# A change to a kernel

A Trainium2 kernel in Tile for eight cores. Each change is traced through the code before it is run; then its result is given, and at the end why.

## The inputs

From the reference program:

~~~python
D_MODEL = 1024
BATCH = 1
SEQ = 256
DEPTH = 2
CTX_LEN = 256
GRID_W = 64
N_MOD = 9
D_FF = 2816
NORM_EPS = 1e-6
RWKV_HEAD = 64
D_RWKV = 3 * D_MODEL // 4
RWKV_HEADS = D_RWKV // RWKV_HEAD
DECAY_RANK = 64
ICLR_RANK = 64
GATE_RANK = 128
DECAY_SCALE = 0.606531
GN_EPS = 64e-5
D_FOURIER = D_MODEL // 4
FOURIER_GROUPS = 4
FOURIER_GROUP = D_FOURIER // FOURIER_GROUPS
D_A_IN = 3 * D_RWKV + DECAY_RANK + ICLR_RANK + GATE_RANK
D_EVEN_IN = D_A_IN + D_FOURIER
D_MIX_EVEN = D_RWKV + D_FOURIER
D_CONV = 3 * D_MODEL // 4
CONV_WIDTH = 31
POOL_WIDTHS = (2, 4, 8, 16)
D_POOL = D_MODEL // 4
POOL_GROUP = D_POOL // len(POOL_WIDTHS)
D_ODD_IN = 2 * D_CONV + D_POOL
D_MIX_ODD = D_CONV + D_POOL
kernel_name = 'hybrid_rwkv7_fnet_conformer_pool_dit'
~~~

The reference program's inputs, by name, type and shape, before any split over the cores:

~~~text
x: bfloat16 [1, 256, 1024]
c: bfloat16 [1, 1024]
ctx: bfloat16 [1, 256, 1024]
c_ctx: bfloat16 [1024]
ada_w: bfloat16 [2, 1024, 9216]
ada_b: bfloat16 [2, 9216]
norm_g: bfloat16 [2, 3, 1024]
ffn1_w_gu: bfloat16 [2, 1024, 5632]
ffn1_w_down: bfloat16 [2, 2816, 1024]
ffn2_w_gu: bfloat16 [2, 1024, 5632]
ffn2_w_down: bfloat16 [2, 2816, 1024]
e_w_in: bfloat16 [1, 1024, 2816]
e_mu: bfloat16 [1, 2560]
e_w0: bfloat16 [1, 2, 768]
e_w_up: bfloat16 [1, 2, 64, 768]
e_a0: bfloat16 [1, 2, 768]
e_a_up: bfloat16 [1, 2, 64, 768]
e_g_up: bfloat16 [1, 128, 768]
e_k_k: bfloat16 [1, 768]
e_k_a: bfloat16 [1, 768]
e_r_k: bfloat16 [1, 768]
e_gn_w: bfloat16 [1, 768]
e_gn_b: bfloat16 [1, 768]
e_w_out: bfloat16 [1, 1024, 1024]
o_w_in: bfloat16 [1, 1024, 1792]
o_conv_w: bfloat16 [1, 31, 768]
o_conv_b: bfloat16 [1, 768]
o_cnorm_g: bfloat16 [1, 768]
o_pool_w: bfloat16 [1, 4, 64, 64]
o_pool_scale: bfloat16 [1, 256]
o_w_out: bfloat16 [1, 1024, 1024]
final_g: bfloat16 [1024]
~~~

## The kernel

This version passes the check below. Parts that the changes do not touch are left out, as marked.

~~~python
import numpy as np
import ml_dtypes
import concourse.bass as bass
from concourse import mybir
AX = ("core_a", "core_b", "hbm")
G8 = [list(range(8))]
BF = mybir.dt.bfloat16
F32 = mybir.dt.float32
U16 = mybir.dt.uint16
ALU = mybir.AluOpType
ACT = mybir.ActivationFunctionType
MUL, ADD, SUB, MAX = ALU.mult, ALU.add, ALU.subtract, ALU.max
def input_shard_spec():
    return {
        "x": (None, None, AX),
        "ctx": (None, None, AX),
        "norm_g": (None, None, AX),
        "final_g": (AX,),
        "ffn1_w_down": (None, AX, None),
        "ffn2_w_down": (None, AX, None),
        "o_conv_b": (None, AX),
        "o_conv_w": (None, None, AX),
# ... lines 23 to 30 left out
    def put(name, a):
        off[name] = sum(c.shape[1] for c in cols)
        cols.append(np.asarray(a, np.float32).reshape(128, -1))
# ... lines 34 to 62 left out
def _pool_table():
    out = np.zeros((4, 128, 512), np.float32)
    n = 256
    for gi, w in enumerate((2, 4, 8, 16)):
        m = np.zeros((n, n))
        for t in range(n):
            lo, hi = max(t - w // 2, 0), min(t + (w - 1 - w // 2), n - 1)
            m[lo:hi + 1, t] += 1.0 / (hi - lo + 1)
            m[t, t] -= 1.0
        out[gi] = m.reshape(2, 128, n).transpose(1, 0, 2).reshape(128, 512)
    return out.astype(ml_dtypes.bfloat16)
def _core_table():
    out = np.zeros((8, 128, 2), np.float32)
    out[:6, :, 0] = 1.0
    out[6:, :, 1] = 1.0
    return out
def kernel(tc, ins, outs):
    nc = tc.nc
    V, S, PE, GP = nc.vector, nc.scalar, nc.tensor, nc.gpsimd
# ... lines 82 to 85 left out
    with tc.tile_pool(name="sb", bufs=1) as sb, \
            tc.tile_pool(name="wk", bufs=2) as wk, \
            tc.tile_pool(name="pm", bufs=4, space=bass.MemoryType.PSUM) as pm, \
            tc.tile_pool(name="px", bufs=3, space=bass.MemoryType.PSUM) as px:
        cnt = [0]
        cur = [sb]
        GLOBAL = {"ada", "gu", "dn", "ag262", "ag132", "ag256", "a2a256", "a2a128", "snd256", "snd128", "g", "sg", "u", "act256", "act128", "rb", "dg", "sq", "bb",
                  "h0", "h1", "red", "rs", "pay262", "pay132", "hl", "gb", "xt"}
        slp = [None]
        LATE = {"gg", "bon", "b1", "bg", "gw", "fab", "sgt", "sgb", "yn", "yn2"}
        def T(shape, dt=BF, name="t"):
            cnt[0] += 1
            return cur[0].tile(shape, dt, name="%s_%d" % (name, cnt[0]))
        def W(shape, dt=BF, tag="w", bufs=2, pool=None):
            cnt[0] += 1
            if pool is not None:
                return pool.tile(shape, dt, name="%s_%d" % (tag, cnt[0]), tag=tag, bufs=bufs)
            pool = wk if tag in GLOBAL else slp[0] if tag in LATE else cur[0]
            return pool.tile(shape, dt, name="%s_%d" % (tag, cnt[0]), tag=tag, bufs=bufs)
        def MM():
            cnt[0] += 1
            return pm.tile([128, 512], F32, name="mm_%d" % cnt[0], tag="mm")
        def AU():
            cnt[0] += 1
            return px.tile([128, 512], F32, name="au_%d" % cnt[0], tag="au")
        pid = nc.sync.partition_id()
        hc = pid % 6
        last = {}
        def D(out, in_, after=None):
            i = nc.sync.dma_start(out=out, in_=in_)
            for a in ([] if after is None else [after]):
                tc.add_manual_dep(i.ins, a.ins.name,
                                  mybir.DependencyInfo(mybir.DependencyClass.Sync, mybir.DependencyReason.DATA),
                                  reason="bulk load behind an exchange")
            return i
        cst = T([128, carr.shape[1]], BF, "cst")
        def C(name, n=128):
            return cst[:, coff[name]:coff[name] + n]
# ... lines 124 to 136 left out
        def warm(n, after=None):
            ps = AU()
            for _ in range(n):
                m = PE.matmul(ps[:], lhsT=zt[:], rhs=zt[:].unsqueeze(1).to_broadcast([128, 4, 128]), start=True, stop=True)
                if after is not None:
                    tc.add_manual_dep(m.ins, after.ins.name, mybir.DependencyInfo(mybir.DependencyClass.NoSync, mybir.DependencyReason.DATA),
                                      reason="issue order")
        NV = 80
# ... lines 145 to 147 left out
        def vec(eng, name, src, n=1, p0=0, p1=128, after=None):
            vcol[name] = nv[0]
            i = eng.dma_start(out=vb[p0:p1, nv[0]:nv[0] + n], in_=src, allow_slow_non_contiguous=True)
            if after is not None:
                tc.add_manual_dep(i.ins, after.ins.name,
                                  mybir.DependencyInfo(mybir.DependencyClass.Sync, mybir.DependencyReason.DATA),
                                  reason="small load behind an exchange")
            nv[0] += n
        def col(ap):
            return ap.unsqueeze(1)
        def vv(name, i=0):
            return vf[:, vcol[name] + i:vcol[name] + i + 1]
        vcol["ab0"], vcol["ab1"], vcol["ng"] = 0, 9, 18
        nv[0] = 24
        ada = {}
        def load_ada(l, js, after=None):
            for j in js:
                ada[l, j] = W([128, 8, 128], BF, "ada", 5)
                D(ada[l, j][:], ins["ada_w"][l, :, bass.ds(j * 1024 + pid * 128, 128)].rearrange("(p k) c -> p k c", p=128), after)
# ... lines 167 to 173 left out
        def load_gu(name, l, after=None, w=None, qs=(0, 1)):
            if w is None:
                w = W([128, 8, 704], BF, "gu", 2)
            for q in qs:
                D(w[:, :, q * 352:(q + 1) * 352],
                  ins[name][l, :, bass.ds(q * 2816 + pid * 352, 352)].rearrange("(k p) c -> p k c", p=128), after)
            return w
        def load_dn(name, l, after=None):
            w = W([128, 3, 1024], BF, "dn", 2)
            D(w[:, 0:2, :], ins[name][l, 0:256, :].rearrange("(k p) c -> p k c", p=128), after)
            D(w[0:96, 2, :], ins[name][l, 256:352, :], after)
            return w
        gu0 = load_gu("ffn1_w_gu", 0)
        ow = T([128, 8, 256], BF, "ow")
# ... lines 188 to 192 left out
        mx = tc.alloc_tile_pool(name="mx", bufs=1)
        ewp = tc.alloc_tile_pool(name="ewp", bufs=1)
        ew = ewp.tile([128, 8, 768], BF, name="ew")
        wuw = mx.tile([128, 2, 128], BF, name="wuw")
        wua = mx.tile([128, 2, 128], BF, name="wua")
        gup = mx.tile([128, 128], BF, name="gup")
        ewo = mx.tile([128, 8, 128], BF, name="ewo")
        xww = mx.tile([128, 2, 256], BF, name="xww")
# ... lines 201 to 204 left out
        def load_ew(i, o, after=None):
            D(ew[:, :, 128 * i:128 * (i + 1)], ewin[:, bass.ds(o, 128)].rearrange("(k p) c -> p k c", p=128), after)
        def loads_b(after):
            D(cst[:, 256:], cdram[:, 256:], after)
            load_ada(0, (4, 3), after)
            D(ew[:, :, 384:640], ewin[:, 2304:2560].rearrange("(k p) c -> p k c", p=128), after)
            load_ew(1, hc * 128 + 768, after)
            load_ew(2, hc * 128 + 1536, after)
        def loads_vec(after):
            mu0 = ins["e_mu"][0]
            Q = nc.sync
            vec(Q, "mu_r", mu0[0:2304].rearrange("(j c) -> c j", j=3)[bass.ds(hc * 128, 128), :], 3, after=after)
            vec(Q, "mu_wg", mu0[2304:2560].rearrange("(j p) -> p j", p=128), 2, after=after)
            vec(Q, "a0", ins["e_a0"][0].rearrange("d c -> c d")[bass.ds(hc * 128, 128), :], 2, after=after)
            for nm in ("e_k_k", "e_k_a", "e_r_k", "e_gn_w", "e_gn_b"):
                vec(Q, nm, col(ins[nm][0][bass.ds(hc * 128, 128)]), after=after)
            for d in range(2):
                D(wuw[0:64, d, :], ins["e_w_up"][0, d, :, bass.ds(hc * 128, 128)], after)
                D(wuw[64:65, d, :], ins["e_w0"][0, d:d + 1, bass.ds(hc * 128, 128)], after)
                D(wua[64:128, d, :], ins["e_a_up"][0, d, :, bass.ds(hc * 128, 128)], after)
        def loads_c(after):
            load_ew(0, hc * 128, after)
            D(gup[:], ins["e_g_up"][0, :, bass.ds(hc * 128, 128)], after)
            load_ew(5, 2560 + (pid % 2) * 128, after)
            D(cm[:], mdram[bass.ds(pid, 1), :, :].rearrange("o p c -> p (o c)"), after)
            Q = nc.sync
            vec(Q, "final_g", col(ins["final_g"][:]), after=after)
            vec(Q, "cb", col(ins["o_conv_b"][0]), 1, 0, 96, after=after)
            vec(Q, "cg", col(ins["o_cnorm_g"][0]), 1, 0, 96, after=after)
            vec(Q, "ps", col(ins["o_pool_scale"][0]), 1, 96, 128, after=after)
            vec(Q, "cw", ins["o_conv_w"][0].rearrange("w c -> c w"), 31, 0, 96, after=after)
# ... lines 236 to 244 left out
        def order(inst, after):
            tc.add_manual_dep(inst.ins, after.ins.name,
                              mybir.DependencyInfo(mybir.DependencyClass.NoSync, mybir.DependencyReason.DATA),
                              reason="issue order")
        def do_mod(l, j, after=None):
            ps = AU()
            for k in range(8):
                m = PE.matmul(ps[:, 0:2], lhsT=ada[l, j][:, k, :], rhs=csil[:, k, :], start=(k == 0), stop=(k == 7))
                if after is not None:
                    order(m, after)
            V.tensor_scalar(mod[:, l, j, :], ps[:, 0:2], vv("ab%d" % l, j), None, op0=ADD)
            if j % 3 == 1:
                V.tensor_scalar(gsc[:, l, j // 3, :], mod[:, l, j, :], 1.0, vv("ng", 3 * l + j // 3), op0=ADD, op1=MUL)
            if j % 3 == 2:
                V.tensor_scalar(gate[:, l, j // 3, :], mod[:, l, j, :], 0.5 if j != 5 else 1.0, None, op0=MUL)
        ps = AU()
        PE.matmul(ps[:, 0:24], lhsT=vr[:], rhs=cst[0:24, coff["ident"]:coff["ident"] + 24], start=True, stop=True)
        V.tensor_copy(vf[:, 0:24], ps[:, 0:24])
# ... lines 263 to 265 left out
        for s in (1, 0):
            ps = AU()
            for q in range(2):
                PE.matmul(ps[:, q * 128:(q + 1) * 128], lhsT=xt[s][:, q, :], rhs=C("ident"), start=True, stop=True)
            h[s] = W([128, 256], F32, "h%d" % s, 3 - s)
            V.tensor_copy(h[s][:], ps[:, 0:256])
        NT = {0: 256, 1: 256, 2: 128, 3: 128}
        hcur = {}
        pays = {}
        def hv(s):
            return hcur[s] if s > 0 else h[0][:]
        def stats(src, dst, np_=128, eps=1024e-6 / 8):
            sq = W([128, 256], BF, "sq")
            nt = src.shape[-1]
            if np_ < 128:
                V.memset(sq[:], 0.0)
            S.activation(sq[0:np_, 0:nt], src, ACT.Square)
            ps = AU()
            nq = nt // 128
            for q in range(nq):
                PE.matmul(ps[:, q:q + 1], lhsT=sq[:, q * 128:(q + 1) * 128], rhs=C("ones", 1), start=True, stop=True)
            return V.tensor_scalar(dst, ps[:, 0:nq], eps, None, op0=ADD)
        def allgather(pay, w, stream):
            if w == 256:
                ag = W([128, 8, 262], BF, "ag262", 2)[:, :, 0:256]
            else:
                ag = W([128, 8, w], BF, "ag%d" % w, {262: 2, 132: 3, 130: 2}.get(w, 1))[:]
            with tc.collective(replica_groups=G8, shared_outs=[ag], sems=1, stream=stream) as cc:
                inc = cc.remote_dma_broadcast_einops(ag.bitcast(U16), pay[:].bitcast(U16), remote_sem=cc.sems[0], repeat="R p f -> S p R f")
                last["trig"] = cc.last_trigger
                cc.wait_inc(cc.sems[0], inc, acquire=[ag])
            return ag
        def alltoall(src, stream, nt, after=None):
            if nt == 256:
                ag = W([128, 8, 262], BF, "ag262", 2)[:, :, 0:256]
            else:
                ag = W([128, 8, nt], BF, "a2a%d" % nt, 2)[:]
            with tc.collective(replica_groups=G8, shared_outs=[ag], sems=1, stream=stream) as cc:
                inc = cc.remote_dma_broadcast_einops(ag, src[:], remote_sem=cc.sems[0], rearrange="R p S f -> S p R f")
                last["trig"] = cc.last_trigger
                if after is not None:
                    order(cc.last_trigger, after)
                cc.wait_inc(cc.sems[0], inc, acquire=[ag])
            return ag
        def norm_send(s, l, n):
            nt, ms = NT[s], int(s == 1)
            w = nt + 2 + nt // 64
            pay = W([128, w], BF, "pay%d" % w, 3)
            src = hv(s)
            V.tensor_scalar(pay[:, 0:nt], src, gsc[:, l, n, ms:ms + 1], None, op0=MUL)
            V.tensor_copy(pay[:, nt:nt + 1], mod[:, l, 3 * n, ms:ms + 1])
            V.memset(pay[:, nt + 1:nt + 2], 0.0)
            last["pay%d" % s] = stats(src, pay[:, nt + 2:w].bitcast(F32))
            return allgather(pay, w, "s%d" % s)
        def rstd_tok(st):
            nq = st.shape[-1]
            red = W([128, 2], F32, "red")
            last["red"] = V.reduce_sum(red[:, 0:nq], st.rearrange("p r t -> p t r"), axis=mybir.AxisListType.X)
            rs = W([128, 2], F32, "rs")
            GP.tensor_tensor(rs[:, 0:nq], red[:, 0:nq], nhalf[:, 0:nq], op=ALU.pow)
            return rs
        def rstd_bcast(st, nch):
            nq = st.shape[-1]
            rs = rstd_tok(st)
            hl = W([128, 2, 2], BF, "hl")
            V.tensor_scalar(hl[:, 0, 0:nq], rs[:, 0:nq], float(np.sqrt(nch)), None, op0=MUL)
            V.scalar_tensor_tensor(hl[:, 1, 0:nq], rs[:, 0:nq], float(np.sqrt(nch)), hl[:, 0, 0:nq], op0=MUL, op1=SUB)
            ps = AU()
            for q in range(nq):
                for e in range(2):
                    PE.matmul(ps[:, q * 128:(q + 1) * 128], lhsT=hl[:, e, q:q + 1].to_broadcast([128, 128]), rhs=C("ident"),
                              start=(e == 0), stop=(e == 1))
            rb = W([128, 256], F32, "rb", 3)
            S.copy(rb[:, 0:nq * 128], ps[:, 0:nq * 128])
            return rb
        MT = ((0, 128), (128, 128), (256, 96))
        def ffn(s, l, n, gu, dn, hn, bbs=None, own=True, split=False):
            nt, ms = NT[s], int(s == 1)
            ag = pays[s]
            act = W([128, 3, nt], BF, "act%d" % nt, 2)
            rb = None
            ev = []
            for i, (m0, mn) in enumerate(MT):
                pg = MM()
                pu = MM() if nt == 256 else pg
                uo = 0 if nt == 256 else 256
                nw = nt + 1 if own else nt
                for q, ps, o in ((0, pg, 0), (1, pu, uo)):
                    for k in range(8):
                        last["gu%d" % s] = PE.matmul(ps[0:mn, o:o + nw], lhsT=gu[:, k, q * 352 + m0:q * 352 + m0 + mn], rhs=ag[:, k, 0:nw],
                                                     start=(k == 0), stop=(k == 7))
                ev.append((i, mn, pg, pu, uo))
                if nt == 128 and i == 0:
                    continue
                if rb is None:
                    rb = rstd_bcast(ag[:, :, nt + 2:].bitcast(F32), 1024)
                    last["red%d" % s] = last["red"]
                for i_, mn_, pg_, pu_, uo_ in ev:
                    if own:
                        bb = W([128, 2], F32, "bb", 8)
                        bbs.append(bb)
                        V.tensor_scalar(bb[0:mn_, 0:1], pg_[0:mn_, nt:nt + 1], 1.0, None, op0=MUL)
                        V.tensor_copy(bb[0:mn_, 1:2], pu_[0:mn_, uo_ + nt:uo_ + nt + 1])
                    bb = bbs[i_]
                    g = W([128, 256], F32, "g", 2)[0:mn_, 0:nt]
                    u = W([128, 256], F32, "u", 2)[0:mn_, 0:nt]
                    sg = W([128, 256], F32, "sg", 2)[0:mn_, 0:nt]
                    V.tensor_tensor(g, pg_[0:mn_, 0:nt], rb[0:mn_, 0:nt], op=MUL)
                    V.tensor_tensor(u, pu_[0:mn_, uo_:uo_ + nt], rb[0:mn_, 0:nt], op=MUL)
                    last["silu"] = S.activation(sg, g, ACT.Silu, bias=bb[0:mn_, 0:1])
                    V.scalar_tensor_tensor(act[0:mn_, i_, :], u, bb[0:mn_, 1:2], sg, op0=ADD, op1=MUL)
                ev = []
                if split and i == 1:
                    yield
            yield
            snd = W([128, 8, nt], BF, "snd%d" % nt, 1 if nt == 256 else 2)
            per = 512 // nt
            nb = 8 // per
            def evac(m2, ps):
                dst = snd[:, m2 * per:m2 * per + per, :].rearrange("p a b -> p (a b)")
                if m2 % 2 == 0:
                    S.copy(dst, ps[:])
                else:
                    last["dve"] = last["snd%d" % s] = V.tensor_copy(dst, ps[:])
            def down(ps, m2, e, i):
                m = m2 * per + e
                m0, mn = MT[i]
                last["dn%d" % s] = PE.matmul(ps[:, e * nt:(e + 1) * nt], lhsT=dn[0:mn, i, m * 128:(m + 1) * 128], rhs=act[0:mn, i, :],
                                             start=(i == 0 and (e == 0 or nt == 256)), stop=(i == 2), skip_group_check=(nt == 128))
            if nt == 256:
                for m2 in range(nb):
                    ps = MM()
                    for e in range(per):
                        for i in range(3):
                            down(ps, m2, e, i)
                    evac(m2, ps)
                    if m2 == nb // 2 - 1:
                        yield
            else:
                pss = [MM() for _ in range(nb)]
                for i in range(2):
                    for m2 in range(nb):
                        for e in range(per):
                            down(pss[m2], m2, e, i)
                yield
                for m2 in range(nb):
                    for e in range(per):
                        down(pss[m2], m2, e, 2)
                    evac(m2, pss[m2])
            rc = alltoall(snd, "s%d" % s, nt)
            yield
            ps = AU()
            for k in range(8):
                PE.matmul(ps[:, 0:nt], lhsT=C("ident"), rhs=rc[:, k, :], start=(k == 0), stop=(k == 7))
            o = hn[:] if s < 2 else hn[:, (s - 2) * 128:(s - 1) * 128]
            V.scalar_tensor_tensor(o, ps[:, 0:nt], gate[:, l, n, ms:ms + 1], hcur[s], op0=MUL, op1=ADD)
            hcur[s] = o
            yield
        PEQ = {mybir.EngineType.PE}
        def step(g, k=1):
            for _ in range(k):
                next(g)
        def send(s, l, n):
            pays[s] = norm_send(s, l, n)
        def set_halves():
            hcur[2], hcur[3] = h[0][:, 0:128], h[0][:, 128:256]
        def ffn_chain(stages, mods=(), hook=None, fill=lambda: None):
            set_halves()
            gens = []
            hn = None
            for l, n, gu, dn in stages:
                hn = W([128, 256], F32, "h0", 3)
                bbs = []
                gens.append((ffn(2, l, n, gu, dn, hn, bbs=bbs), ffn(3, l, n, gu, dn, hn, bbs=bbs, own=False)))
            for s in (2, 3):
                send(s, *stages[0][0:2])
            warm(8)
            step(gens[0][0])
            for i, (a, b) in enumerate(gens):
                nxt = i + 1 < len(gens)
                step(a, 2)
                fill()
                step(b)
                if not nxt and hook is not None:
                    hook(last["red3"])
                step(a)
                step(b)
                if nxt:
                    send(2, *stages[i + 1][0:2])
                    fill()
                step(b)
                fill()
                for j in (mods[i] if i < len(mods) else ()):
                    do_mod(*j)
                if nxt:
                    step(gens[i + 1][0])
                step(b)
                if nxt:
                    send(3, *stages[i + 1][0:2])
                    fill()
            h[0] = hn
        def outproj(pay, w, gcol, s, l):
            ag = allgather(pay, 256, "s%d" % s)
            warm(14)
            ps = AU()
            for k in range(8):
                PE.matmul(ps[:, 0:256], lhsT=w[:, k, :], rhs=ag[:, k, :], start=(k == 0), stop=(k == 7))
            hn = W([128, 256], F32, "h%d" % s, 3 - s)
            V.scalar_tensor_tensor(hn[:], ps[:, 0:256], gcol, h[s][:], op0=MUL, op1=ADD)
            h[s] = hn
        half_ka = T([128, 4], F32, "half_ka")
        ha0 = T([128, 2], F32, "ha0")
        mus = T([128, 5, 2], F32, "mus")
        rkb = T([128, 128], BF, "rkb")
        dm = ewp.tile([128, 5, 2, 128], BF, name="dm")
        def mixer_consts():
            order(V.tensor_copy(hm[:], C("hm", 2)), last["pay1"])
            order(V.tensor_copy(vf[:, 24:36], vb[:, 24:36]), last["pay1"])
            V.tensor_scalar(half_ka[:, 0:1], vv("e_k_a"), 0.5, None, op0=MUL)
            V.tensor_scalar(half_ka[:, 1:2], vv("e_k_a"), -0.5, 1.0, op0=MUL, op1=ADD)
            V.tensor_scalar(ha0[:], vf[:, vcol["a0"]:vcol["a0"] + 2], 0.5, None, op0=MUL)
            m5 = vf[:, vcol["mu_r"]:vcol["mu_r"] + 5]
            V.tensor_scalar(mus[:, :, 0], m5, -1.0, 1.0, op0=MUL, op1=ADD)
            V.tensor_scalar(mus[:, :, 1], m5, 0.5, None, op0=MUL)
            V.tensor_scalar(rkb[:], C("blk"), vv("e_r_k"), None, op0=MUL)
            for mi in (3, 1, 2, 0, 4):
                for e in range(2):
                    S.activation(dm[:, mi, e, :], C("ident"), ACT.Copy, scale=mus[:, mi, e:e + 1])
        def proj_mm(ag, w0):
            ps = MM()
            for k in range(8):
                last["proj0"] = PE.matmul(ps[:, 0:257], lhsT=ew[:, k, w0:w0 + 128], rhs=ag[:, k, 0:257], start=(k == 0), stop=(k == 7))
            return ps
        def proj_post(ps, rb, mi, th=None):
            bb = W([128, 1], F32, "zb", 3, pool=ewp)
            V.tensor_copy(bb[:], ps[:, 256:257])
            z = T([128, 256], BF, "z")
            if mi is None:
                t0 = W([128, 256], F32, "zt", 1, pool=ewp)
                V.tensor_tensor(t0[:], ps[:, 0:256], rb[:], op=MUL)
                S.activation(z[:], t0[:], ACT.Identity, bias=bb[:])
                return z
            zp = W([128, 258], BF, "zp", 3, pool=ewp)
            V.tensor_tensor(zp[:, 1:257], ps[:, 0:256], rb[:], op=MUL)
            V.tensor_scalar(zp[:, 0:258:257], ps[:, 256:257].to_broadcast([128, 2]), -1.0, None, op0=MUL)
            p2 = AU()
            PE.matmul(p2[:, 0:256], lhsT=dm[:, mi, 0, :], rhs=zp[:, 1:257], start=True, stop=False)
            PE.matmul(p2[:, 0:256], lhsT=dm[:, mi, 1, :], rhs=zp[:, 0:256], start=False, stop=False)
            PE.matmul(p2[:, 0:256], lhsT=dm[:, mi, 1, :], rhs=zp[:, 2:258], start=False, stop=True)
            if th is not None:
                S.activation(th, p2[0:64, 0:256], ACT.Tanh, bias=bb[0:64])
            S.activation(z[:], p2[:, 0:256], ACT.Identity, bias=bb[:])
            return z
        def proj(ag, rb, w0, mi):
            return proj_post(proj_mm(ag, w0), rb, mi)
        def rsq_heads(sq, scale, lo, tag):
            ps = AU()
            for q in range(2):
                PE.matmul(ps[:, 2 * q:2 * q + 2], lhsT=sq[:, q * 128:(q + 1) * 128], rhs=C("hm", 2), start=True, stop=True)
            t = W([128, 4], F32, tag + "a", 2)
            V.tensor_scalar(t[:], ps[:, 0:4], scale, lo, op0=MUL, op1=(MAX if scale == 1.0 else ADD))
            t2 = W([128, 4], F32, tag + "b", 2)
            GP.tensor_tensor(t2[:], t[:], nhalf[:], op=ALU.pow)
            wx = W([128, 4, 64], BF, tag + "w", 2)
            V.tensor_copy(wx[:], t2[:].unsqueeze(2).to_broadcast([128, 4, 64]))
            po = AU()
            for q in range(2):
                PE.matmul(po[:, q * 128:(q + 1) * 128], lhsT=wx[:, 2 * q:2 * q + 2, :].rearrange("p h x -> p (h x)"), rhs=C("ident"), start=True, stop=True)
            return po
        def features(s, f):
            lat = s == 0
            ag = pays[s]
            pz = [proj_mm(ag, 384), proj_mm(ag, 128)]
            rb = rstd_bcast(ag[:, :, 258:262].bitcast(F32), 1024)
            yield
            wad = proj_post(pz[0], rb, 3, xww[0:64, s, :])
            k = proj_post(pz[1], rb, 1)
            yield
            pw_ = MM()
            for q in range(2):
                PE.matmul(pw_[:, q * 256:(q + 1) * 256], lhsT=xww[:, s, q * 128:(q + 1) * 128], rhs=wuw[:].rearrange("p d c -> p (d c)"), start=True, stop=True)
            thw = W([128, 2, 2, 128], BF, "thw", 1, pool=ewp)
            S.activation(thw[:].rearrange("p q d c -> p (q d c)"), pw_[:], ACT.Tanh, scale=0.5)
            yield
            pcs = MM()
            for d in range(2):
                for q in range(2):
                    o = pcs[:, d * 256 + q * 128:d * 256 + q * 128 + 128]
                    PE.matmul(o, lhsT=thw[:, q, d, :], rhs=C("mi%d" % d), start=True, stop=False)
                    PE.matmul(o, lhsT=C("ones"), rhs=C("mi%d" % d), start=False, stop=True)
            LS = -0.3032655
            we = T([128, 2, 4, 66], BF, "we")
# ... lines 558 to 566 left out
            f["wcs"] = wcs
            yield
            kkr = W([128, 256], BF, "kkr", 1, pool=ewp)
            V.tensor_scalar(kkr[:], k[:], vv("e_k_k"), None, op0=MUL)
            sq = W([128, 256], BF, "kksq", 1, pool=ewp)
            V.tensor_tensor(sq[:], kkr[:], kkr[:], op=MUL)
            prn = rsq_heads(sq, 1.0, 1e-24, "rn")
            yield
            pa_ = MM()
            for d in range(2):
                PE.matmul(pa_[:, d * 256:(d + 1) * 256], lhsT=wua[:, d, :], rhs=wad[:], start=True, stop=True)
# ... lines 578 to 592 left out
            def b2(t):
                return t[:].unsqueeze(1).to_broadcast([128, 2, 256])
# ... lines 595 to 610 left out
            def v5(a):
                return a.rearrange("p (c t) -> p c t", t=64)
# ... lines 613 to 651 left out
        def scan_group(s, d, f, X, Y, res):
            lat = s == 0
            P_ = slp[0] if lat else mx
# ... lines 655 to 664 left out
            def bc(m, n):
                return m.unsqueeze(1).to_broadcast([128, n, 128])
            def cc(name, n):
                return C(name, 64).unsqueeze(1).to_broadcast([128, n, 64])
            def unit64(out, o, lhsT, rhs):
                for c in range(2):
                    r_ = slice(c * 64, c * 64 + 64)
                    m = PE.matmul(out[r_, o:o + rhs.shape[-1]], lhsT=lhsT[r_], rhs=rhs[r_], start=True, stop=True)
                return m
# ... lines 674 to 716 left out
            for l in range(2, 7):
# ... lines 718 to 735 left out
                if l == 2 and lat:
                    for src, dst in ((qx, ff), (kx, ee)):
                        ps = MM()
                        for b in range(2):
                            sl = slice(b * 128, (b + 1) * 128)
                            PE.matmul(ps[:, b * 256:(b + 1) * 256], lhsT=src[:, d, sl], rhs=pr[:, d, 2:4, sl], start=True, stop=True)
                        V.tensor_tensor(dst[:].rearrange("p b h t -> p (b h) t"), ps[:].rearrange("p (g t) -> p g t", t=128), bc(C("mi%d" % d), 4), op=MUL)
            ps = MM()
            for u in range(4):
                last["tt%d" % s] = unit64(ps, u * 128, tt[:, u, :], pb[:, u, :])
# ... lines 746 to 749 left out
            V.tensor_scalar(he[:].rearrange("p b (h x) -> p (b h) x", h=2), p4[:, :, 64:128], -1.0, None, op0=MUL)
            yield
            phi = W([128, 4, 128], BF, "phi", 2, pool=P_)
            for b in range(2):
                pp = MM()
                PE.matmul(pp[:, 0:256], lhsT=C("ident"), rhs=bc(C("ident"), 2), start=True, stop=False)
                PE.matmul(pp[:, 0:256], lhsT=ge[:, b, :], rhs=kqe[:, b, :, 1, :], start=False, stop=True)
                S.copy(phi[:, 2 * b:2 * b + 2, :].rearrange("p c x -> p (c x)"), pp[:, 0:256])
            if lat:
                rft = W([128, 2, 128], BF, "rft", 2, pool=P_)
                ps = MM()
                for b in range(2):
                    PE.matmul(ps[:, b * 256:(b + 1) * 256], lhsT=ge[:, b, :], rhs=ff[:, b, :, :], start=True, stop=True)
# ... lines 763 to 766 left out
                for b in range(2):
                    yo = Y[:].rearrange("p (h t) -> p h t", h=2)[:, :, b * 128:(b + 1) * 128]
                    PE.matmul(yo, lhsT=ve[b][:], rhs=ee[:, b, :, :], start=False, stop=False, skip_group_check=True)
                    PE.matmul(yo, lhsT=he[:, b, :], rhs=ff[:, b, :, :], start=False, stop=False, skip_group_check=True)
            yield
            gh = last["tt%d" % s]
            X = X[d] if lat else None
            for ci in (range(4) if d == 0 else range(3, -1, -1)):
                b, c = divmod(ci, 2)
                if lat:
                    PE.matmul(Y[:].rearrange("p (h t) -> p h t", h=2)[:, :, ci * 64:(ci + 1) * 64], lhsT=X[:],
                              rhs=rft[:, b, c * 64:c * 64 + 64].unsqueeze(1).to_broadcast([128, 2, 64]),
                              start=False, stop=False, skip_group_check=True)
                    if ci == (3 if d == 0 else 0):
                        break
                ps = AU()
                order(PE.matmul(ps[:, 0:128], lhsT=kqe[:, b, c, 0, :], rhs=ve[b][:], start=True, stop=False), last.get("rec%d" % d, gh))
                PE.matmul(ps[:, 0:128], lhsT=kqe[:, b, c, 1, :], rhs=he[:, b, :], start=False, stop=(X is None))
                if X is not None:
                    last["rec%d" % d] = PE.matmul(ps[:, 0:128], lhsT=phi[:, ci, :], rhs=X[:], start=False, stop=True)
                Xn = W([128, 128], BF, "X%d" % d, 3, pool=P_)
                V.scalar_tensor_tensor(Xn[:], ps[:, 0:128], f["wcs"][:, d, ci, :], C("blk"), op0=MUL, op1=MUL)
                X = Xn
                yield
            res[d] = X
        def lockstep(gens):
            gens = list(gens)
            while gens:
                for g_ in list(gens):
                    try:
                        next(g_)
                    except StopIteration:
                        gens.remove(g_)
        def fourier(u):
            ab = W([128, 2, 256], BF, "fab", 1)
            for tt in range(2):
                ps = AU()
                PE.matmul(ps[:, 0:256], lhsT=u[:, tt * 128:(tt + 1) * 128], rhs=C("fc", 256), start=True, stop=True)
                S.copy(ab[:, tt, :], ps[:, 0:256])
            ps = AU()
            i = 0
            for tt in range(2):
                for q, nm in ((0, "ct"), (1, "st")):
                    PE.matmul(ps[:, 0:256], lhsT=ab[:, tt, q * 128:(q + 1) * 128], rhs=C("%s%d" % (nm, tt), 256), start=(i == 0), stop=(i == 3))
                    i += 1
            return ps
        w_od = {}
        def hook_ctx(after):
            pass
        def hook_lat(after):
            load_ada(0, (2,), after)
            dn0.append(load_dn("ffn1_w_down", 0, after))
            loads_b(after)
        def loads_d(after):
            D(ewo[:], ins["e_w_out"][0, :, bass.ds(pid * 128, 128)].rearrange("(k p) c -> p k c", p=128), after)
            load_ada(0, (5, 6, 7, 8), after)
            w_od["gu1"] = load_gu("ffn2_w_gu", 0, after)
            w_od["dn1"] = load_dn("ffn2_w_down", 0, after)
            w_od["gu2"] = load_gu("ffn1_w_gu", 1, after)
            w_od["dn2"] = load_dn("ffn1_w_down", 1, after)
            D(ow[:, :, 0:96],owin[:, bass.ds(pid * 96, 96)].rearrange("(k p) c -> p k c", p=128))
            D(ow[:, :, 96:192],owin[:, bass.ds(768 + pid * 96, 96)].rearrange("(k p) c -> p k c", p=128))
            D(ow[:, :, 192:256],
                             owin[:, bass.ds(1536 + (pid // 2) * 64, 64)].rearrange("(k p) c -> p k c", p=128))
            D(owo[0:96, :, :],ins["o_w_out"][0, 0:768, bass.ds(pid * 128, 128)].rearrange("(k p) c -> p k c", p=96))
            D(owo[96:128, :, :],ins["o_w_out"][0, 768:1024, bass.ds(pid * 128, 128)].rearrange("(k p) c -> p k c", p=32))
            D(pw[0:64, 96:128],ins["o_pool_w"][0, bass.ds(pid // 2, 1), :, bass.ds((pid % 2) * 32, 32)].rearrange("o c d -> (o c) d"))
            D(pbm[:],pdram[bass.ds(pid // 2, 1), :, :].rearrange("o p (a t) -> p (o a) t", a=2))
            load_ada(1, (0, 1, 2), after)
        dn0 = []
        def ffn_pair():
            hcur[1] = h[1][:]
            set_halves()
            for s in (1, 2, 3):
                send(s, 0, 0)
            hook_lat(last["pay3"])
            h1n = W([128, 256], F32, "h1", 2)
            h0n = W([128, 256], F32, "h0", 3)
            bbs = []
            c = ffn(1, 0, 0, gu0, dn0[0], h1n, bbs=[])
            a = ffn(2, 0, 0, gu0, dn0[0], h0n, bbs=bbs)
            b = ffn(3, 0, 0, gu0, dn0[0], h0n, bbs=bbs, own=False, split=True)
            step(c)
            step(a)
            for j in (2, 4, 3):
                do_mod(0, j)
            step(c, 2)
            loads_vec(last["snd1"])
            step(b)
            step(c)
            send(1, 0, 1)
            mixer_consts()
            step(b)
            order(S.activation(warmth[:], warmth[:], ACT.Exp), last["silu"])
            step(a, 2)
            step(b, 2)
            loads_c(last["snd3"])
            cur[0] = mx
            step(fc)
            step(a)
            step(b)
            step(fc)
            h[0] = h0n
            pays[0] = norm_send(0, 0, 1)
            loads_d(last["pay0"])
        f_c, f_l = {}, {}
        fc = features(1, f_c)
        with tc.manual_schedule(engines=PEQ):
            ffn_pair()
        for _ in fc:
# ... lines 877 to 888 left out
        slp[0] = tc.alloc_tile_pool(name="sl", bufs=1, reuse_waits="tile")
        Yt = px.tile([128, 512], F32, name="Yt", tag="Y", bufs=1)
        order(PE.matmul(Yt[:], lhsT=C("zero"), rhs=C("ct0", 512), start=True, stop=False, skip_group_check=True), last["proj0"])
        lsc = [scan_group(0, d, f_l, Xs, Yt, [None, None]) for d in range(2)]
        lockstep(sc + lsc)
        for j in (0, 1, 2):
            do_mod(1, j, last["tt1"])
        f_l["later"]()
        tail = tc.manual_schedule(engines=PEQ)
        tail.__enter__()
        yb = W([128, 256], BF, "yb", 1)
        S.copy(yb[0:64, :], Yt[0:64, 0:256])
        V.tensor_copy(yb[64:128, :], Yt[64:128, 256:512])
        pyc = AU()
        PE.matmul(pyc[:, 0:256], lhsT=C("cmat"), rhs=yb[:], start=True, stop=True)
        ysq = W([128, 256], BF, "ysq", 1)
# ... lines 905 to 913 left out
        tail.__exit__(None, None, None)
        slp[0].release()
        mx.release()
        od = tc.alloc_tile_pool(name="od", bufs=1, reuse_waits="tile")
        cur[0] = od
        load_ada(1, (3, 4, 5))
        dgw = T([96, 31, 96], BF, "dgw")
        taps = list(range(31))
        def filler():
            for _ in range(6):
                if taps:
                    w = taps.pop(0)
                    order(V.tensor_scalar(dgw[:, w, :], cst[0:96, coff["ident"]:coff["ident"] + 96],
                                           vf[0:96, vcol["cw"] + w:vcol["cw"] + w + 1], None, op0=MUL), last["dve"])
        w3 = {}
        def loads_3(after):
            w3["gu"] = load_gu("ffn2_w_gu", 1, after)
        with tc.manual_schedule(engines=PEQ):
            ffn_chain([(0, 2, w_od["gu1"], w_od["dn1"]), (1, 0, w_od["gu2"], w_od["dn2"])], [[], [(1, 3), (1, 4), (1, 5)]], loads_3, filler)
        oddr = tc.manual_schedule(engines=PEQ)
        oddr.__enter__()
        warm(8)
        ag = norm_send(0, 1, 1)
        warm(10)
        zps = {}
        rb = None
        for nm, c0, mn in (("gb", 96, 96), ("ga", 0, 96), ("q", 192, 64)):
            zps[nm] = ps = MM()
            for k in range(8):
                PE.matmul(ps[0:mn, 0:257], lhsT=ow[:, k, c0:c0 + mn], rhs=ag[:, k, 0:257], start=(k == 0), stop=(k == 7))
            if nm == "ga":
                rb = rstd_bcast(ag[:, :, 258:262].bitcast(F32), 1024)
                w3["dn"] = load_dn("ffn2_w_down", 1, last["red"])
                load_ada(1, (6, 7, 8), last["red"])
        warm(5)
        zz = {}
        for nm, mn in (("gb", 96), ("ga", 96), ("q", 64)):
            ps = zps[nm]
            bb = W([128, 1], F32, "ob" + nm, 1)
            V.tensor_scalar(bb[0:mn], ps[0:mn, 256:257], 0.5 if nm != "q" else 1.0, None, op0=MUL)
            t0 = W([128, 256], F32, "ot" + nm, 1)
            V.tensor_tensor(t0[0:mn], ps[0:mn, 0:256], rb[0:mn], op=MUL)
            zz[nm] = (t0, bb)
        th = W([128, 256], F32, "oth", 1)
        S.activation(th[0:96], zz["gb"][0][0:96], ACT.Tanh, scale=0.5, bias=zz["gb"][1][0:96])
        ga5 = W([128, 256], F32, "oth1", 1)
        V.tensor_scalar(ga5[0:96], zz["ga"][0][0:96], 0.5, zz["ga"][1][0:96], op0=MUL, op1=ADD)
        up = T([96, 288], BF, "up")
        GP.memset(up[:], 0.0)
        V.scalar_tensor_tensor(up[:, 15:271], th[0:96], 1.0, ga5[0:96], op0=ADD, op1=MUL)
        qt = T([128, 256], BF, "qt")
        GP.memset(qt[:], 0.0)
        S.activation(qt[0:64], zz["q"][0][0:64], ACT.Identity, bias=zz["q"][1][0:64])
        pc = MM()
        for w in range(31):
            PE.matmul(pc[0:96, 0:256], lhsT=dgw[:, w, :], rhs=up[:, w:w + 256], start=(w == 0), stop=(w == 30))
        u1 = W([128, 256], F32, "u1", 1)
        S.activation(u1[0:96], pc[0:96, 0:256], ACT.Identity, bias=vf[0:96, vcol["cb"]:vcol["cb"] + 1])
        cpay = T([128, 4], BF, "cpay")
        stats(u1[0:96], cpay[:].bitcast(F32), 96, 768e-6 / 8)
        cag = allgather(cpay, 4, "s0")
        mix1 = T([128, 256], BF, "mix1")
        qm = W([128, 2, 128], BF, "qm", 1)
        ps = AU()
        for tt in range(2):
            PE.matmul(ps[:, tt * 128:(tt + 1) * 128], lhsT=qt[:, tt * 128:(tt + 1) * 128], rhs=pw[:], start=True, stop=True)
        V.tensor_copy(qm[:].rearrange("p a b -> p (a b)"), ps[:, 0:256])
        ps = AU()
        for tt in range(2):
            PE.matmul(ps[:, 0:256], lhsT=qm[:, tt, :], rhs=pbm[:, tt, :], start=(tt == 0), stop=(tt == 1))
        V.tensor_scalar(mix1[96:128, :], ps[96:128, 0:256], vf[96:128, vcol["ps"]:vcol["ps"] + 1], None, op0=MUL)
        rb = rstd_bcast(cag.bitcast(F32), 768)
        u2 = W([128, 256], F32, "u2", 1)
        V.tensor_tensor(u2[0:96], u1[0:96], rb[0:96], op=MUL)
        S.activation(mix1[0:96, :], u2[0:96], ACT.Silu, scale=vf[0:96, vcol["cg"]:vcol["cg"] + 1])
        outproj(mix1, owo, gate[:, 1, 1, 0:1], 0, 1)
        oddr.__exit__(None, None, None)
        for j in (6, 7, 8):
            do_mod(1, j, last["gu3"])
        with tc.manual_schedule(engines=PEQ):
            ffn_chain([(1, 2, w3["gu"], w3["dn"])])
        for q in range(2):
            src = hcur[2 + q]
            fin = W([128, 128], BF, "fin", 2)
            V.tensor_scalar(fin[:], src, vv("final_g"), None, op0=MUL)
            fpay = W([128, 130], BF, "fpay", 2)
            ps = AU()
            PE.matmul(ps[:, 0:128], lhsT=fin[:], rhs=C("ident"), start=True, stop=True)
            S.copy(fpay[:, 0:128], ps[:, 0:128])
            stats(src, fpay[:, 128:130].bitcast(F32))
            fag = allgather(fpay, 130, "s%d" % (2 + q))
            rs = rstd_tok(fag[:, :, 128:130].bitcast(F32))
            ot = W([128, 8, 128], BF, "ot", 2)
            V.tensor_scalar(ot[:], fag[:, :, 0:128], rs[:, 0:1], 32.0, op0=MUL, op1=MUL)
            nc.sync.dma_start(out=outs[0][0, q * 128:(q + 1) * 128, :], in_=ot[:].rearrange("p r c -> p (r c)"))
        od.release()
~~~

## The check

Each version is built for the chip and then run in the instruction-level simulator with its race detector on. The run must end, and the outputs must be finite and agree with the reference within bounds. A version can fail by a data race, a semaphore race, a deadlock, NaN or inf, wrong values, a read of memory that it has not written, or a refusal by the build. The simulator fills memory that was never written with NaN and refuses most reads of bytes that still belong to an earlier tile. Tile gives a tile its slot at its first write; tiles of one tag take their slots in the order in which the code first writes them, while other ready work may be reordered; a deadlock over slots is found when the kernel is built.

## Change 1, to the kernel above

~~~diff
--- before.py
+++ after.py
@@ -339,14 +339,14 @@
             S.copy(rb[:, 0:nq * 128], ps[:, 0:nq * 128])
             return rb
         MT = ((0, 128), (128, 128), (256, 96))
-        def ffn(s, l, n, gu, dn, hn, bbs=None, own=True, split=False):
+        def ffn(s, l, n, gu, dn, hn, bbs=None, own=True):
             nt, ms = NT[s], int(s == 1)
             ag = pays[s]
             act = W([128, 3, nt], BF, "act%d" % nt, 2)
             rb = None
             ev = []
             for i, (m0, mn) in enumerate(MT):
-                pg = MM()
+                pg = AU() if s == 3 and i == 0 else MM()
                 pu = MM() if nt == 256 else pg
                 uo = 0 if nt == 256 else 256
                 nw = nt + 1 if own else nt
@@ -356,6 +356,7 @@
                                                      start=(k == 0), stop=(k == 7))
                 ev.append((i, mn, pg, pu, uo))
                 if nt == 128 and i == 0:
+                    yield
                     continue
                 if rb is None:
                     rb = rstd_bcast(ag[:, :, nt + 2:].bitcast(F32), 1024)
@@ -375,7 +376,7 @@
                     last["silu"] = S.activation(sg, g, ACT.Silu, bias=bb[0:mn_, 0:1])
                     V.scalar_tensor_tensor(act[0:mn_, i_, :], u, bb[0:mn_, 1:2], sg, op0=ADD, op1=MUL)
                 ev = []
-                if split and i == 1:
+                if nt == 128 and i == 1:
                     yield
             yield
             snd = W([128, 8, nt], BF, "snd%d" % nt, 1 if nt == 256 else 2)
@@ -429,44 +430,46 @@
             pays[s] = norm_send(s, l, n)
         def set_halves():
             hcur[2], hcur[3] = h[0][:, 0:128], h[0][:, 128:256]
-        def ffn_chain(stages, mods=(), hook=None, fill=lambda: None):
+        def ffn_chain(stages, post, mods=(), hook=None, fill=lambda: None, warmup=5):
             set_halves()
             gens = []
-            hn = None
             for l, n, gu, dn in stages:
                 hn = W([128, 256], F32, "h0", 3)
                 bbs = []
                 gens.append((ffn(2, l, n, gu, dn, hn, bbs=bbs), ffn(3, l, n, gu, dn, hn, bbs=bbs, own=False)))
             for s in (2, 3):
                 send(s, *stages[0][0:2])
-            warm(8)
-            step(gens[0][0])
+            warm(warmup)
             for i, (a, b) in enumerate(gens):
                 nxt = i + 1 < len(gens)
+                step(a, 3)
+                step(b, 2)
+                if not nxt and hook is not None:
+                    hook(last["red3"])
                 step(a, 2)
                 fill()
                 step(b)
-                if not nxt and hook is not None:
-                    hook(last["red3"])
+                step(b)
                 step(a)
-                step(b)
                 if nxt:
                     send(2, *stages[i + 1][0:2])
-                    fill()
+                else:
+                    post(2)
+                fill()
                 step(b)
                 fill()
                 for j in (mods[i] if i < len(mods) else ()):
                     do_mod(*j)
-                if nxt:
-                    step(gens[i + 1][0])
                 step(b)
                 if nxt:
                     send(3, *stages[i + 1][0:2])
-                    fill()
+                else:
+                    post(3)
+                fill()
             h[0] = hn
         def outproj(pay, w, gcol, s, l):
             ag = allgather(pay, 256, "s%d" % s)
-            warm(14)
+            warm(6)
             ps = AU()
             for k in range(8):
                 PE.matmul(ps[:, 0:256], lhsT=w[:, k, :], rhs=ag[:, k, :], start=(k == 0), stop=(k == 7))
@@ -845,14 +848,14 @@
             bbs = []
             c = ffn(1, 0, 0, gu0, dn0[0], h1n, bbs=[])
             a = ffn(2, 0, 0, gu0, dn0[0], h0n, bbs=bbs)
-            b = ffn(3, 0, 0, gu0, dn0[0], h0n, bbs=bbs, own=False, split=True)
+            b = ffn(3, 0, 0, gu0, dn0[0], h0n, bbs=bbs, own=False)
             step(c)
-            step(a)
+            step(a, 3)
             for j in (2, 4, 3):
                 do_mod(0, j)
             step(c, 2)
             loads_vec(last["snd1"])
-            step(b)
+            step(b, 2)
             step(c)
             send(1, 0, 1)
             mixer_consts()
@@ -929,31 +932,34 @@
         def loads_3(after):
             w3["gu"] = load_gu("ffn2_w_gu", 1, after)
         with tc.manual_schedule(engines=PEQ):
-            ffn_chain([(0, 2, w_od["gu1"], w_od["dn1"]), (1, 0, w_od["gu2"], w_od["dn2"])], [[], [(1, 3), (1, 4), (1, 5)]], loads_3, filler)
+            ffn_chain([(0, 2, w_od["gu1"], w_od["dn1"]), (1, 0, w_od["gu2"], w_od["dn2"])], lambda s: send(s, 1, 1), [[], [(1, 3), (1, 4), (1, 5)]], loads_3, filler)
         oddr = tc.manual_schedule(engines=PEQ)
         oddr.__enter__()
-        warm(8)
-        ag = norm_send(0, 1, 1)
-        warm(10)
-        zps = {}
-        rb = None
-        for nm, c0, mn in (("gb", 96, 96), ("ga", 0, 96), ("q", 192, 64)):
-            zps[nm] = ps = MM()
-            for k in range(8):
-                PE.matmul(ps[0:mn, 0:257], lhsT=ow[:, k, c0:c0 + mn], rhs=ag[:, k, 0:257], start=(k == 0), stop=(k == 7))
-            if nm == "ga":
-                rb = rstd_bcast(ag[:, :, 258:262].bitcast(F32), 1024)
-                w3["dn"] = load_dn("ffn2_w_down", 1, last["red"])
-                load_ada(1, (6, 7, 8), last["red"])
-        warm(5)
         zz = {}
         for nm, mn in (("gb", 96), ("ga", 96), ("q", 64)):
-            ps = zps[nm]
-            bb = W([128, 1], F32, "ob" + nm, 1)
-            V.tensor_scalar(bb[0:mn], ps[0:mn, 256:257], 0.5 if nm != "q" else 1.0, None, op0=MUL)
-            t0 = W([128, 256], F32, "ot" + nm, 1)
-            V.tensor_tensor(t0[0:mn], ps[0:mn, 0:256], rb[0:mn], op=MUL)
-            zz[nm] = (t0, bb)
+            zz[nm] = (MM(), W([128, 256], F32, "ot" + nm, 1), W([128, 1], F32, "ob" + nm, 1))
+        OD = (("gb", 96, 96), ("ga", 0, 96), ("q", 192, 64))
+        for hf in range(2):
+            ag = pays[2 + hf]
+            o = hf * 256
+            nw = 129 if hf == 0 else 128
+            for nm, c0, mn in OD:
+                for k in range(8):
+                    PE.matmul(zz[nm][0][0:mn, o:o + nw], lhsT=ow[:, k, c0:c0 + mn], rhs=ag[:, k, 0:nw], start=(k == 0), stop=(k == 7))
+                if nm == "ga":
+                    rb = rstd_bcast(ag[:, :, 130:132].bitcast(F32), 1024)
+                    if hf == 1:
+                        w3["dn"] = load_dn("ffn2_w_down", 1, last["red"])
+                        load_ada(1, (6, 7, 8), last["red"])
+            for nm, c0, mn in OD:
+                ps, t0, bb = zz[nm]
+                if hf == 0:
+                    V.tensor_scalar(bb[0:mn], ps[0:mn, 128:129], 0.5 if nm != "q" else 1.0, None, op0=MUL)
+                V.tensor_tensor(t0[0:mn, hf * 128:hf * 128 + 128], ps[0:mn, o:o + 128], rb[0:mn, 0:128], op=MUL)
+            if hf == 0:
+                warm(6)
+        warm(5)
+        zz = {nm: v[1:] for nm, v in zz.items()}
         th = W([128, 256], F32, "oth", 1)
         S.activation(th[0:96], zz["gb"][0][0:96], ACT.Tanh, scale=0.5, bias=zz["gb"][1][0:96])
         ga5 = W([128, 256], F32, "oth1", 1)
@@ -990,10 +996,9 @@
         oddr.__exit__(None, None, None)
         for j in (6, 7, 8):
             do_mod(1, j, last["gu3"])
-        with tc.manual_schedule(engines=PEQ):
-            ffn_chain([(1, 2, w3["gu"], w3["dn"])])
-        for q in range(2):
-            src = hcur[2 + q]
+        def final(s):
+            q = s - 2
+            src = hcur[s]
             fin = W([128, 128], BF, "fin", 2)
             V.tensor_scalar(fin[:], src, vv("final_g"), None, op0=MUL)
             fpay = W([128, 130], BF, "fpay", 2)
@@ -1001,9 +1006,11 @@
             PE.matmul(ps[:, 0:128], lhsT=fin[:], rhs=C("ident"), start=True, stop=True)
             S.copy(fpay[:, 0:128], ps[:, 0:128])
             stats(src, fpay[:, 128:130].bitcast(F32))
-            fag = allgather(fpay, 130, "s%d" % (2 + q))
+            fag = allgather(fpay, 130, "s%d" % s)
             rs = rstd_tok(fag[:, :, 128:130].bitcast(F32))
             ot = W([128, 8, 128], BF, "ot", 2)
             V.tensor_scalar(ot[:], fag[:, :, 0:128], rs[:, 0:1], 32.0, op0=MUL, op1=MUL)
             nc.sync.dma_start(out=outs[0][0, q * 128:(q + 1) * 128, :], in_=ot[:].rearrange("p r c -> p (r c)"))
+        with tc.manual_schedule(engines=PEQ):
+            ffn_chain([(1, 2, w3["gu"], w3["dn"])], final)
         od.release()
~~~

### Trace

**Step 1. The hunks in order.**
- `ffn` loses `split`. `pg` becomes `AU()` for `s == 3`, `i == 0`. For `nt == 128` it yields after `i == 0` and after `i == 1`. Touched: tags `mm` (4 banks) and `au` (3 banks), and the yield counts.
- `ffn_chain` gains `post` and `warmup`, reorders its steps, moves `hook`, and calls `post(2)` and `post(3)` in the last stage. Touched: `pay132`, `ag132`, `gsc`, `mod`, `au`.
- `outproj` warms 6 times instead of 14.
- `ffn_pair` has new step counts.
- The odd layer's input: `norm_send(0, 1, 1)` is removed and replaced by `lambda s: send(s, 1, 1)` as `post`. The projections run in two halves from `pays[2]` and `pays[3]` into three `MM()` banks.
- The last loop becomes `final(s)`, called through `post`.

**Step 2. Yield counts.** For `nt == 128` the yields now come after gate/up 0 (1), after 1 (2), after 2 (3), after the first two down parts (4), after the alltoall (5), and after the sum (6).
- In `ffn_pair`, `a` takes 3+2+1 = 6 and `b` takes 2+1+2+1 = 6.
- `c` has `nt == 256`, so it meets no new yield and still takes 1+2+1 = 4.
- In `ffn_chain`, `a` takes 3+2+1 = 6 and `b` takes 2+1+1+1+1 = 6.

No generator runs past its end, and `pays[s]` is read only at a generator's first step, after the matching `send`.

**Step 3. Does the `AU` bank for `b` starve the others under the fixed PE order?** `b` writes its `i == 0` output at columns 0..127 and 256..383, inside 512 fp32 columns. Between that and its evacuation at `i == 1`, only `rstd_bcast` asks for another `AU()`. That makes two live banks out of three, and the evacuation waits only on matmuls already issued. The second group's `start=True` clears only written-bits of a finished group, whose data stays, as the Trainium skill's PSUM page states. This closes.

**Step 4. `mm` banks in a chain stage.** `a` uses M1, M2, M3 and `b` uses M4 at `i == 1`. The two `pss` banks of `a` take M1 and M2, which are evacuated after `rb` of `a`, whose matmuls come earlier. `b` at `i == 2` takes M3, also already evacuable. The down banks of `b` follow the `evac` copies of `a`. No bank waits on a later PE instruction.

**Step 5. Is `last["red3"]` set when `hook` is called?** `step(b, 2)` passes `last["red%d" % s] = last["red"]` at `i == 1`, so it is the current stage's value. The `gu` tag has two slots: the new load follows `gu2` and takes the slot of `gu1`, whose matmuls ended in stage 0. This closes.

**Step 6. Fill count.** Each stage calls `fill()` four times at 6 taps each. Stage 0 writes 24 taps. The first fill of stage 1 reaches 30 and the second writes the last one, so `dgw` is complete before the `pc` matmuls. `last["dve"]` already exists from `ffn_pair`.

**Step 7. What does `post(2)` read, and who wrote it?** In the first chain, `post` is `send(s, 1, 1)`, hence `norm_send(2, 1, 1)` with `ms = 0`. It executes `V.tensor_scalar(pay[:, 0:nt], src, gsc[:, l, n, ms:ms + 1], ...)`, reading `gsc[:, 1, 1, 0]`. It also executes `V.tensor_copy(pay[:, nt:nt + 1], mod[:, l, 3 * n, ms:ms + 1])`, reading `mod[:, 1, 3, 0]`.

The writers are in `do_mod(l, j)`. `mod[:, 1, 3, :]` comes from `do_mod(1, 3)`, and `gsc[:, 1, 1, :]` comes from `do_mod(1, 4)`, because `j % 3 == 1` and `j // 3 == 1`. The printed calls for `l = 1` are `for j in (0, 1, 2)` before the tail, `mods` with `[[], [(1, 3), (1, 4), (1, 5)]]`, and `for j in (6, 7, 8)` after the odd layer.

Running the loop by hand:
- At `i = 0`, `nxt` is true: `send(2, 1, 0)` reads `gsc[:, 1, 0]` and `mod[:, 1, 0]`, which `do_mod(1, 1)` and `do_mod(1, 0)` wrote. `mods[0]` is empty.
- At `i = 1`, `nxt` is false: after `step(a)` the code takes `else: post(2)`. Only then come `fill()`, `step(b)`, `fill()` and `for j in (mods[i] ...): do_mod(*j)`.

So `post(2)` is traced before `do_mod(1, 3)` and `do_mod(1, 4)`.

**Step 8. Can reordering rescue it?** Dependencies follow the code order. The later write by `do_mod(1, 4)` is a write after the read in `norm_send`, so it must wait for that read. No schedule puts the write first. In the old code, `norm_send(0, 1, 1)` came after the whole chain, which included `mods[1]`.

**Step 9. What is in those bytes?** The allocations of `mod` and `gsc` are in omitted lines, so whether something fills them first cannot be read. Every printed writer goes index by index through `do_mod`. With no earlier fill, `gsc[:, 1, 1, 0]` and `mod[:, 1, 3, 0]` were never written and the simulator holds NaN there. The first offending access is the scalar operand of the `pay` multiply on the Vector engine, and the payload then carries NaN to all cores through the allgather.

**Step 10. `post(3)`.** It follows the `mods` loop, so both its operands are written. Only half 2 (tokens 0..127) is hit, but its bias column also feeds `bb` for both halves.

**Step 11. The odd projections.** For `hf = 0`, columns 0..128 are written and for `hf = 1` columns 256..383. `rb[0:mn, 0:128]` is filled by `S.copy` with `nq = 1`. `bb` comes from column 128, which `hf = 0` writes. The group starts in one bank are sequential, and the second `start` clears bits but not data. The three banks leave one `mm` for `pc`, and nothing else asks for `mm` in between. These places close.

**Step 12. `final`.** It is called with `post(2)` and `post(3)` in the one-stage chain, after `hcur[s] = o`. It reads no modulation table, only `final_g`, which was loaded early. The `fin`, `fpay` and `ot` tags have two buffers for two calls. The second chain passes no `mods`, and `do_mod(1, 6..8)` precede it, so its sends and gate are defined.

**Step 13. Weighing.** The bank, slot and yield checks close, so no build deadlock was found. The fault of step 7 holds on every schedule: `norm_send(2, 1, 1)` reads modulation entries before their only printed writers. The forecast is a read of never-written memory. The nearest alternative is the same fault reported as a NaN.

Verdict before the run: it reads memory that it has not written, or goes out of bounds (chance of passing: 4 in 100).

### Result

The version read memory that it had not written, or went out of bounds.

~~~text
concourse.bass_interp.WorkerFailure: Worker process crashed during simulation: 1 (exit code 1), 2 (exit code 1), 3 (exit code 1), 4 (exit code 1), 5 (exit code 1), 6 (exit code 1), 7 (exit code 1), 8 (exit code 1)
Worker 1 raised RuntimeError: Attempt to read data for sbuf tensor mod_21_163 (id: 32) accessed memory that's uninitialized
(The other workers' errors are in this exception's `raised`, and on stderr.)
~~~

## Trying a fix

Step 7 already found this fault. The message's `mod` tensor (`mod_21_163`, id 32) is the one whose `mod[:, 1, 3, 0]` is read by `norm_send(2, 1, 1)` before `do_mod(1, 3)`. Moving the three calls to `mods[0]` supplies `mod`, `gsc` and `gate` before `post(2)`.

~~~diff
--- before.py
+++ after.py
@@ -933,5 +933,5 @@
             w3["gu"] = load_gu("ffn2_w_gu", 1, after)
         with tc.manual_schedule(engines=PEQ):
-            ffn_chain([(0, 2, w_od["gu1"], w_od["dn1"]), (1, 0, w_od["gu2"], w_od["dn2"])], lambda s: send(s, 1, 1), [[], [(1, 3), (1, 4), (1, 5)]], loads_3, filler)
+            ffn_chain([(0, 2, w_od["gu1"], w_od["dn1"]), (1, 0, w_od["gu2"], w_od["dn2"])], lambda s: send(s, 1, 1), [[(1, 3), (1, 4), (1, 5)], []], loads_3, filler)
         oddr = tc.manual_schedule(engines=PEQ)
         oddr.__enter__()
~~~

All three modulation columns are now written in stage 0, one stage before `post(2)`. Their `ada` tiles are requested before the chain, and their slots come from tiles whose `do_mod` calls are traced earlier, so the fixed PE order gains no cycle. Each call takes one `au` bank that its own evacuation frees. No tile is added. A second fault behind the first, in the two-half projections or in `final`, is the remaining risk. Chance of passing: 87 in 100.

The patched version passed the check.

The run confirms that the values exist when `post(2)` reads them, in the simulator only, as the patched version was not run on a chip. The patch cures the fault and gives up only the place of the three calls in stage 1; before `post(2)` in that stage would also do. The forecast's "whose `do_mod` calls are traced earlier" is partly a guess at left-out lines: `do_mod(0, 7)` and `do_mod(0, 8)` are not printed.

## Why change 1 failed

Tile takes dependencies in code order, so a read that is traced before its writer cannot be served by it. Before the change, `norm_send(0, 1, 1)` stood after the whole chain, hence after `mods[1]`, and that place protected the read.

A chip would be harmed too (not run): with the order fixed by the code, the payload would take whatever bytes `mod` and `gsc` held.

The trace in hindsight. Steps 7 and 8 decided it, by the real cause.

Step 9 is false in "The first offending access is the scalar operand of the `pay` multiply". The refused read was of `mod`, so it was the copy of `mod[:, 1, 3, 0:1]`. It may have gone ahead because it does not need `src`, while the multiply does, and only PE is under `manual_schedule`, or a left-out line may have filled `gsc`; the message does not tell. Nor did the payload carry NaN to all cores, as step 9 goes on to say: the run ended at the refused read.

The result settles step 9's open doubt for `mod`: no earlier fill covered all the entries that were read. For `gsc` the message says nothing.

Step 2 is too narrow in saying that `pays[s]` is read only at a generator's first step: the odd layer's `ag = pays[2 + hf]` reads it too, also after its send. The bank, yield and `dgw` counts recount correctly. The pass of the patched version shows that no deadlock or race lay behind the first fault in the simulator.

To carry over. When a read is moved earlier in the code, check for each entry it reads that the call that writes it still comes before it in code order. Inside a loop, follow the trip in which the read now stands.
